# A change to a kernel

A Trainium2 kernel in raw Bass. Each change is traced through the code before it is run; then its result is given, and at the end why.

## The inputs

From the reference program:

~~~python
D_MODEL = 1024
BATCH = 1
SEQ = 256
DEPTH = 2
CHUNK = 64
N_MIXERS = 2
RMS_EPS = 1e-6
SWA_WINDOW = 128
SWA_CHUNKS = SWA_WINDOW // CHUNK
A_HEADS = 16
A_KV_HEADS = 4
A_GROUP = A_HEADS // A_KV_HEADS
A_HEAD_DIM = 64
A_Q_DIM = A_HEADS * A_HEAD_DIM
A_KV_DIM = A_KV_HEADS * A_HEAD_DIM
A_QKV_DIM = A_Q_DIM + 2 * A_KV_DIM
B_QK_HEADS = 8
B_V_HEADS = 16
B_HEAD_DIM = 128
B_QK_DIM = B_QK_HEADS * B_HEAD_DIM
B_V_DIM = B_V_HEADS * B_HEAD_DIM
B_CONV_DIM = 2 * B_QK_DIM + B_V_DIM
B_IN_DIM = B_CONV_DIM + B_V_DIM + 2 * B_V_HEADS
CONV_WIDTH = 4
D_FF_DENSE = 2816
N_EXPERTS = 8
TOP_K = 2
D_FF_EXPERT = 3584
kernel_name = 'hybrid_swa_sink_gdn_moe_trunk'
_drawn_inputs = setup_inputs
def setup_inputs(seed: int = 0) -> dict:
    key = jax.random.key(seed)
    ks = jax.random.split(key, 24)
    n_a = (DEPTH + 1) // 2
    n_b = DEPTH // 2
    f32 = jnp.float32
    def w(k, shape, fan_in):
        return jax.random.normal(k, shape, f32) * (fan_in ** -0.5)
    dt = jnp.exp(jax.random.uniform(ks[9], (n_b, B_V_HEADS), f32, np.log(1e-3), np.log(1e-1)))
    return {
        'x': jax.random.normal(ks[0], (BATCH, SEQ, D_MODEL), f32),
        'norm_g': 1.0 + 0.02 * jax.random.normal(ks[1], (DEPTH, 2, D_MODEL), f32),
        'final_norm_g': 1.0 + 0.02 * jax.random.normal(ks[2], (D_MODEL,), f32),
        'attn_w_qkv': w(ks[3], (n_a, D_MODEL, A_QKV_DIM), D_MODEL),
        'attn_b_qkv': 0.02 * jax.random.normal(ks[4], (n_a, A_QKV_DIM), f32),
        'attn_sinks': 0.5 * jax.random.normal(ks[5], (n_a, A_HEADS), f32),
        'attn_w_o': w(ks[6], (n_a, A_Q_DIM, D_MODEL), A_Q_DIM),
        'dn_w_in': w(ks[7], (n_b, D_MODEL, B_IN_DIM), D_MODEL),
        'dn_conv_w': w(ks[8], (n_b, CONV_WIDTH, B_CONV_DIM), CONV_WIDTH),
        'dn_a_log': jnp.log(jax.random.uniform(ks[10], (n_b, B_V_HEADS), f32, 1.0, 16.0)),
        'dn_dt_bias': dt + jnp.log(-jnp.expm1(-dt)),
        'dn_norm_g': 1.0 + 0.02 * jax.random.normal(ks[11], (n_b, B_HEAD_DIM), f32),
        'dn_w_o': w(ks[12], (n_b, B_V_DIM, D_MODEL), B_V_DIM),
        'ffn_w_gate': w(ks[13], (n_a, D_MODEL, D_FF_DENSE), D_MODEL),
        'ffn_w_up': w(ks[14], (n_a, D_MODEL, D_FF_DENSE), D_MODEL),
        'ffn_w_down': w(ks[15], (n_a, D_FF_DENSE, D_MODEL), D_FF_DENSE),
        'moe_w_router': w(ks[16], (n_b, D_MODEL, N_EXPERTS), D_MODEL),
        'moe_w_gate': w(ks[17], (n_b, N_EXPERTS, D_MODEL, D_FF_EXPERT), D_MODEL),
        'moe_w_up': w(ks[18], (n_b, N_EXPERTS, D_MODEL, D_FF_EXPERT), D_MODEL),
        'moe_w_down': w(ks[19], (n_b, N_EXPERTS, D_FF_EXPERT, D_MODEL), D_FF_EXPERT),
    }
def setup_inputs(seed=0):
    import zlib
    import numpy as np
    out = dict(_drawn_inputs(seed))
    spreads = {}
    factors = {}
    for name, (base, spread) in spreads.items():
        noise = np.random.default_rng([zlib.crc32(name.encode()), seed]).standard_normal(out[name].shape)
        drawn = base * np.exp(spread * noise) if base else spread * noise
        out[name] = jnp.asarray(drawn.astype(out[name].dtype))
    for name, factor in factors.items():
        out[name] = (out[name] * factor).astype(out[name].dtype)
    return out
~~~

## The kernel

This version passes the check below. Parts that the changes do not touch are left out, as marked.

~~~python
from contextlib import ExitStack
import numpy as np
import concourse.bass as bass
from concourse import mybir
ALU = mybir.AluOpType
ACT = mybir.ActivationFunctionType
F32 = mybir.dt.float32
F32R = mybir.dt.float32r
I32 = mybir.dt.int32
U32 = mybir.dt.uint32
AX_X = mybir.AxisListType.X
P = 128
SEQ = 256
TB = SEQ // P
D = 1024
KT = D // P
EPS = 1e-6
CHUNK = 64
NCH = SEQ // CHUNK
HEADS, KV_HEADS, HD = 16, 4, 64
QKV = (HEADS + 2 * KV_HEADS) * HD
PAIRS = HEADS // 2
# ... lines 23 to 25 left out
VH = 16
GROUPS = 4
GH = VH // GROUPS
# ... lines 29 to 54 left out
def alibi():
# ... lines 56 to 58 left out
    first = a.copy()
    first[:, :, :CHUNK] = -BIG
    return np.ascontiguousarray(np.stack([first, a]).astype(np.float32).reshape(2, P, PAIRS * P))
def trunk(nc, x, norm_g, final_norm_g, w_qkv, b_qkv, sinks, w_o, w_in, conv_w, a_log, dt_bias, dn_norm_g,
# ... lines 63 to 65 left out
    bank = [b[:, :] for b in psum]
# ... lines 67 to 73 left out
    xhi = at("xhi", 2048, 96, F32R)
    xlo = at("xlo", 2048, 104, F32R)
# ... lines 76 to 78 left out
    S = at("S", GH * BH, 131.875)[:, :].rearrange("p (h d) -> p h d", h=GH)
# ... lines 80 to 82 left out
    qT = at("qT", HEADS * SEQ, W0 + 24)[0:HD, :].rearrange("p (n h q) -> p n h q", n=NCH, h=HEADS)
    kT = at("kT", KV_HEADS * (CHUNK + SEQ), W0 + 40)[0:HD, :].rearrange("p (h t) -> p h t", h=KV_HEADS)
# ... lines 85 to 98 left out
    onhi = at("onhi", 4 * SEQ, W0 + 20, F32R)
    onlo = at("onlo", 4 * SEQ, W0 + 24, F32R)
    prj_v = at("prj_v", TB * 512, W0 + 4)[:, :].rearrange("p (b d) -> p b d", b=TB)
    attnT, wT = eight("attnT", 28), eight("wT", 32)
    cvall = at("cvall", 8 * SEQ, W0 + 36)[:, :].rearrange("p (n f) -> p n f", n=8)
# ... lines 104 to 125 left out
    hTf = at("hTf", KT * SEQ, W0 + 34)[:, :].rearrange("p (k t) -> p k t", k=KT)
# ... lines 127 to 162 left out
    with ExitStack() as ctx:
        def sem(name):
            if name not in sems:
                sems[name] = ctx.enter_context(nc.semaphore(name))
            return sems[name]
        landed = [sem(f"panel_landed{n}") for n in range(RAW)]
        hi_ready, lo_ready, panel_used = sem("hi_ready"), sem("lo_ready"), sem("panel_used")
# ... lines 170 to 196 left out
        PROJ, WO = {}, {}
# ... lines 198 to 202 left out
                n0, half = 2 * QK_DIM + m // 4 * V_DIM + g * 512, m % 2
                panels.append((w_in[half * 512:half * 512 + 512, n0:n0 + 512].rearrange("(k p) n -> p k n", p=P), 4))
        def out_panel(g, h):
            WO[g, h] = len(panels)
            panels.append((dn_w_o[g * 512:g * 512 + 512, h * 512:h * 512 + 512].rearrange("(k p) n -> p k n", p=P), 4))
        for m in range(6):
            project_panel(0, m)
        LIST = []
        for g in range(GROUPS):
            LIST.append(len(panels))
# ... lines 213 to 220 stand in the diff
        EP = FFE // 256 * 3
        assert EP % RAW == 0 and EP % SPLIT == 0
        HEAD = 8
        B_MOE = P_MOE + HEAD
        G1, U1, D0, G2, U2, D1, G3, U3, D2, GN, UN, D3 = 0, 4, 8, 12, 16, 20, 24, 26, 28, 32, 36, 40
        D3_LAST = GN
        def slot(t, n, ring):
            return t[:, (n % ring) * PANEL:(n % ring + 1) * PANEL]
        class Split:
            def __init__(self, one):
                self.one, self.n = one, 0
            def upto(self, n):
                while self.n <= min(n, P_MOE - 1):
                    self.one(self.n, self.n)
                    self.n += 1
        def last_turn(engine):
# ... lines 237 to 245 stand in the diff
            tile = (2 * g + t) if t < 2 else (8 + 2 * g + t - 2) if t < 4 else (16 + 4 * g + t - 4)
            return convw_v[:, w, tile:tile + 1]
        def group_part(g):
            return oall[g % 2]
        def head_src(f):
            b_ = bank[f % 4][0:HD, :]
            return b_.rearrange("p (h t) -> p h t", h=2) if f < 2 else b_.rearrange("p (h n q) -> p h n q", h=2, n=NCH)
        def head_dst(f):
            if f < 2:
                return kT[:, 2 * f:2 * f + 2, CHUNK:]
# ... lines 256 to 258 left out
        def _(sp):
# ... lines 260 to 284 left out
            sp.wait_ge(sem("x_ready"), 2)
# ... lines 286 to 289 left out
            sp.wait_ge(sem("o_done"), TB * GROUPS)
# ... lines 291 to 340 left out
        def _(pool):
# ... lines 342 to 375 left out
            def off_diagonal(g, lv):
                o = off0 if lv % 2 else off1
                if lv >= 3:
                    pool.wait_ge(sem("P_psum"), (g * (LEVELS - 1) + lv - 2) * 2)
                m_ = tb_(f"level{lv}").unsqueeze(1).broadcast_to([P, 8, P])
                pool.tensor_tensor(o, A, m_, ALU.mult).then_inc(sem("off_ready"), 1)
            for g in range(GROUPS):
# ... lines 383 to 397 left out
                for lv in range(3, LEVELS):
                    off_diagonal(g, lv)
# ... lines 400 to 404 left out
                if g + 1 < GROUPS:
# ... lines 406 to 412 left out
        def _(act):
# ... lines 414 to 418 left out
            def hi(n, v):
# ... lines 420 to 422 left out
                act.copy(slot(whi, n, SPLIT), slot(raw, n, RAW)).then_inc(hi_ready, 1)
            hi_panels = Split(hi)
            def split_hi(norm):
                for j in range(4):
                    act.wait_ge(sem("hT_psum"), 4 * norm + j + 1)
                    for k in range(2 * j, 2 * j + 2):
                        i = act.activation(xhi[:, k * SEQ:(k + 1) * SEQ], bank[j][:, k % 2 * SEQ:(k % 2 + 1) * SEQ],
# ... lines 430 to 445 left out
            act.copy(vsh[HD:P, 0, :], qkv[0:HD, 0, QKV - 256:])
            act.copy(vsh[0:HD, 1, :], qkv[HD:P, 0, QKV - 256:])
            act.copy(vsh[HD:P, 1, :], qkv[0:HD, 1, QKV - 256:]).then_inc(sem("vsh_ready"), 1)
            hi_panels.upto(4)
            def heads_sb(f0, f1, step):
                for f in range(f0, f1, step):
                    act.wait_ge(sem("head_psum"), f + 1)
                    act.copy(head_dst(f), head_src(f)).then_inc(sem("head_sb"), 1)
# ... lines 454 to 466 left out
            def probs_T(n):
# ... lines 468 to 470 left out
                for h in range(2):
                    i = act.copy(pT[:, 4 * h:4 * h + 4, :], bank[h].rearrange("p (j c) -> p j c", j=4))
                i.then_inc(sem("pT_ready"), 1)
            def attended_hi(n):
                act.wait_ge(sem("oT_psum"), n + 1)
                o_ = bank[2 + n % 2].rearrange("p (j t) -> p j t", j=PAIRS)
                act.copy(xhi[:, :].rearrange("p (j t) -> p j t", j=PAIRS)[:, :, n * CHUNK:(n + 1) * CHUNK], o_)\
# ... lines 478 to 493 left out
            for c in range(FCH + 1):
                if c < FCH:
# ... lines 496 to 503 left out
                    act.copy(hhi[:, :], bank[2]).then_inc(sem("hhi_ready"), 1)
# ... lines 505 to 507 left out
            act.copy(hhi[:, 0:256], wba[:, :]).then_inc(sem("wba_hi"), 1)
# ... lines 509 to 511 left out
            act.copy(hid[0:2 * VH, 0:SEQ], bank[4][0:2 * VH, 0:SEQ]).then_inc(sem("baT_ready"), 1)
# ... lines 513 to 522 left out
            def gate_sums():
                act.wait_ge(sem("gsum_psum"), 1)
                act.activation(egc, bank[5][:, 0:32], ACT.Exp)
                act.copy(gc, bank[5][:, 0:32]).then_inc(sem("gate_act"), 1)
                act.wait_ge(sem("gate_dve"), 3)
                act.activation(etail, etail, ACT.Exp).then_inc(sem("gate_act"), 1)
            def four(n):
                return bank[n].rearrange("p (n f) -> p n f", n=4)
            def projected(g, part):
                act.wait_ge(panel_used, PROJ[g, 2 * part + 1] + 1)
                for b in range(TB):
                    i = act.activation((group_part(g), prj_v)[part][:, b, :], bank[6 + b], ACT.Copy, scale=rs[:, b:b + 1])
                i.then_inc(sem(("prj_qk_ready", "prj_v_ready")[part]), 1)
# ... lines 536 to 542 stand in the diff
                hi_panels.upto(P_IN + 2 * part + 4)
                if part == 1:
                    gate_sums()
            hi_panels.upto(LIST[0] + 1)
            for g in range(GROUPS):
                more = g + 1 < GROUPS
                def ahead(place):
                    hi_panels.upto(LIST[g] + AHEAD[g][place] - 1)
                for t in range(8):
                    if t % 4 == 0:
                        act.wait_ge(sem("ch_psum"), 2 * g + t // 4 + 1)
                    act.activation(cvall[:, t, :], conv_src(t), ACT.Copy, scale=tap(g, t, 3)).then_inc(sem("tap_ready"), 1)
                act.wait_ge(sem("z_scaled"), g + 1)
# ... lines 556 to 567 left out
                for b in range(TB):
                    i = act.copy(qk[:, 4 * b:4 * b + 4, :], four(4 + b))
# ... lines 570 to 578 left out
                for b in range(TB):
                    i = act.copy(qkT[:, 4 * b:4 * b + 4, :], four(b))
                i.then_inc(sem("qkT_ready"), 1)
                act.wait_ge(sem("qdT_psum"), g + 1)
                for b in range(TB):
                    i = act.copy(qdecT[:, 4 * b:4 * b + 4, :], four(4 + b))
                i.then_inc(sem("qdT_ready"), 1)
                ahead(2)
                for lv in range(1, LEVELS):
                    u = g * (LEVELS - 1) + lv - 1
                    for b in range(TB):
                        act.wait_ge(sem("P_psum"), 2 * u + b + 1)
                        act.copy(Pm[:, 4 * b:4 * b + 4, :], four(2 + b)).then_inc(sem("P_ready"), 1)
                    if lv < LEVELS - 1:
                        v_ = g * (LEVELS - 2) + lv - 1
                        for b in range(TB):
                            act.wait_ge(sem("T_psum"), 2 * v_ + b + 1)
                            act.copy(T[:, 4 * b:4 * b + 4, :], four(b)).then_inc(sem("T_ready"), 1)
                    if more and lv == 1:
                        projected(g + 1, 1)
                    ahead(2 + lv)
                act.wait_ge(sem("wT_psum"), g + 1)
                for b in range(TB):
                    i = act.copy(wT[:, 4 * b:4 * b + 4, :], four(4 + b))
                i.then_inc(sem("wT_ready"), 1)
                for b in range(TB):
                    act.wait_ge(sem("v_psum"), g * TB + b + 1)
                    act.copy(vnew, bank[2].rearrange("p (h d) -> p h d", h=GH)).then_inc(sem("v_ready"), 1)
# ... lines 607 to 613 left out
            outputs_hi(GROUPS - 1)
            hi_panels.upto(P_MOE - 1)
            for j in range(4):
                act.wait_ge(sem("hT_psum"), 13 + j)
                act.copy(hTf[:, 2 * j:2 * j + 2, :], bank[j].rearrange("p (k t) -> p k t", k=2)).then_inc(sem("hTf_ready"), 1)
            for b in range(TB):
                act.wait_ge(sem("h2_ready"), b + 1)
                act.copy(h2hi[:, b, :], H3[:, b, :]).then_inc(sem("h2hi_ready"), 1)
            def ehi(n, done):
                act.wait_ge(landed[n % RAW], done * (16 * EP // RAW) + 16 * (n // RAW + 1))
                act.wait_ge(panel_used, done * EP + (n - SPLIT + 1))
                act.copy(slot(whi, n, SPLIT), slot(raw, n, RAW)).then_inc(hi_ready, 1)
# ... lines 626 to 630 left out
            def hidden_hi(u, wide_):
                act.wait_ge(sem("ehT_psum"), u + 1)
                for h in range(2 if wide_ else 1):
                    i = act.copy(ehhi[:, h * 512:(h + 1) * 512], bank[6 + h])
                i.then_inc(sem("ehhi_ready"), 1)
            def picked_rows(done):
                for h in range(2):
                    act.wait_ge(sem("pick_psum"), done + (h + 1))
                    act.copy(picked[:, h * 512:(h + 1) * 512], bank[6 + h]).then_inc(sem("picked_ready"), 1)
            def gathered_hi(done):
                for h in range(2):
                    act.wait_ge(sem("gath_psum"), done + (h + 1))
                    act.copy(xhi[:, h * 512:(h + 1) * 512], bank[6 + h]).then_inc(sem("gxhi_ready"), 1)
            def output_hi(used):
                act.wait_ge(panel_used, used)
                for h in range(2):
                    i = act.copy(yhi[:, h * 512:(h + 1) * 512], bank[4 + h])
                i.then_inc(sem("yhi_ready"), 1)
            def body(it, last):
# ... lines 650 to 662 left out
                act.copy(selT[:, :], bank[6][:, 0:256]).then_inc(sem("selT_ready"), 1)
# ... lines 664 to 702 left out
        def _(dve):
# ... lines 704 to 708 left out
            def lo(n, v):
                dve.wait_ge(hi_ready, v + 1)
                dve.tensor_tensor(slot(wlo, n, SPLIT), slot(raw, n, RAW), slot(whi, n, SPLIT).bitcast(F32),
                                  ALU.subtract).then_inc(lo_ready, 1)
            lo_panels = Split(lo)
            def norm(n, g_, h_):
# ... lines 715 to 719 left out
                dve.wait_ge(sem("rs_ready"), n + 1 + 3 * GROUPS)
# ... lines 721 to 724 left out
            def split_lo(norm):
                for j in range(4):
                    dve.wait_ge(sem("xhi_ready"), 4 * norm + j + 1)
                    for k in range(2 * j, 2 * j + 2):
                        s_ = slice(k * SEQ, (k + 1) * SEQ)
                        i = dve.scalar_tensor_tensor(out=xlo[:, s_], in0=bank[j][:, k % 2 * SEQ:(k % 2 + 1) * SEQ],
                                                     scalar=gcol[:, norm * KT + k:norm * KT + k + 1],
                                                     in1=xhi[:, s_].bitcast(F32), op0=ALU.mult, op1=ALU.subtract)
                    i.then_inc(sem("xlo_ready"), 1)
            def add_y(used, nth):
                for h in range(2):
# ... lines 736 to 739 left out
                    i.then_inc(sem("x_ready"), 1)
# ... lines 741 to 749 left out
            for c in range(3):
# ... lines 751 to 754 left out
                for b in range(TB):
                    s_ = slice(QKV_COLS[c], QKV_COLS[c] + 512)
# ... lines 757 to 768 left out
            def largest(n):
# ... lines 770 to 779 left out
                dve.tensor_tensor(es[n], sink8, mx[n], ALU.subtract).then_inc(sem("max_ready"), 1)
# ... lines 781 to 792 left out
            def attended_lo(n):
                dve.wait_ge(sem("oThi_ready"), n + 1)
                x3 = xlo[:, :].rearrange("p (j t) -> p j t", j=PAIRS)[:, :, n * CHUNK:(n + 1) * CHUNK]
                h3 = xhi[:, :].bitcast(F32).rearrange("p (j t) -> p j t", j=PAIRS)[:, :, n * CHUNK:(n + 1) * CHUNK]
                dve.tensor_tensor(x3, bank[2 + n % 2].rearrange("p (j t) -> p j t", j=PAIRS), h3, ALU.subtract)\
# ... lines 798 to 814 left out
            for c in range(FCH + 1):
                if c < FCH:
# ... lines 817 to 819 left out
                    for b in range(TB):
                        s_ = slice(b * 256, b * 256 + 256)
# ... lines 822 to 826 left out
                    dve.tensor_tensor(hlo[:, :], bank[2], hhi[:, :].bitcast(F32), ALU.subtract)\
# ... lines 828 to 832 left out
            dve.tensor_tensor(hlo[:, 0:256], wba[:, :], hhi[:, 0:256].bitcast(F32), ALU.subtract).then_inc(sem("wba_lo"), 1)
# ... lines 834 to 836 left out
            for b in range(TB):
                i = dve.tensor_scalar(ba[:, b * 32:(b + 1) * 32], bank[4][:, SEQ + b * 32:SEQ + (b + 1) * 32], rs[:, b:b + 1], None, ALU.mult)
# ... lines 839 to 856 left out
            dve.tensor_tensor(etail, bank[5][:, 32:64], gc, ALU.subtract).then_inc(sem("gate_dve"), 1)
# ... lines 858 to 860 left out
            dve.wait_ge(loads, 48)
            w3 = wr.rearrange("p (k e) -> p k e", k=KT)
            dve.tensor_tensor(w3, w3, gcol[:, 3 * KT:4 * KT].unsqueeze(2).broadcast_to([P, KT, NE]), ALU.mult)
            dve.memset(ranks[:, :], 0.0).then_inc(sem("router_ready"), 1)
            def z_scaled(g):
                dve.wait_ge(panel_used, PROJ[g, 5] + 1)
                dve.wait_ge(sem("ch_psum"), 2 * g + 1)
                for b in range(TB):
                    i = dve.tensor_scalar(group_part(g)[:, b, :], bank[6 + b], rs[:, b:b + 1], None, ALU.mult)
                i.then_inc(sem("z_scaled"), 1)
            def outputs_lo(g):
# ... lines 872 to 878 stand in the diff
                    s_ = X[:, b, h * 512:(h + 1) * 512]
                    i = dve.tensor_tensor(s_, s_, bank[first_bank(b, h)], ALU.add)
                return i
            def conv_taps(g, half):
                for w in (2, 1, 0):
                    s_ = 3 - w
                    for t in range(4 * half, 4 * half + 4):
                        if w == 2:
                            dve.wait_ge(sem("tap_ready"), 8 * g + t // 2 * 2 + 2)
                        i = dve.scalar_tensor_tensor(out=cvall[:, t, s_:], in0=conv_src(t)[:, 0:SEQ - s_],
                                                     scalar=tap(g, t, w), in1=cvall[:, t, s_:], op0=ALU.mult, op1=ALU.add)
                    if w:
                        link(i)
                i.then_inc(sem("conv_ready"), 1)
            lo_panels.upto(LIST[0] + 1)
            z_scaled(0)
            for g in range(GROUPS):
                def ahead(place):
                    lo_panels.upto(LIST[g] + AHEAD[g][place] - 1)
                conv_taps(g, 0)
                if g:
                    outputs_lo(g - 1)
# ... lines 901 to 906 stand in the diff
                for b in range(TB):
                    col = gc[:, b * VH + g * GH:b * VH + g * GH + GH].unsqueeze(2).broadcast_to([P, GH, P])
                    i = dve.tensor_tensor(E[:, 4 * b:4 * b + 4, :], bank[b].rearrange("p (n f) -> p n f", n=4), col, ALU.subtract)
                link(i)
                i = dve.scalar_tensor_tensor(out=E, in0=E, scalar=-1.0, in1=E, op0=ALU.mult, op1=ALU.min)
                i.then_inc(sem("dec_ready"), 1)
                dve.wait_ge(sem("qk_ready"), g + 1)
                dve.wait_ge(sem("rs_ready"), 3 + 3 * g + 1)
                r3 = r8.rearrange("p (b n) -> p b n", b=TB)
                link(dve.tensor_scalar(r3[:, :, 0:2], r3[:, :, 0:2], BH ** -0.5, None, ALU.mult))
                dve.tensor_tensor(qk, qk, r8.unsqueeze(2).broadcast_to([P, 8, P]), ALU.mult).then_inc(sem("qkn_ready"), 1)
                dve.wait_ge(sem("back_psum"), 2 * g + 2)
                for b in range(TB):
                    be = beta[:, b * VH + g * GH:b * VH + g * GH + GH].unsqueeze(2).broadcast_to([P, GH, P])
# ... lines 921 to 928 stand in the diff
                def shared(b, m):
                    kk = bank[2 + b].rearrange("p (k m f) -> p k m f", k=2, m=2)[:, :, m, :]
                    return kk.unsqueeze(2).broadcast_to([P, 2, 2, P])
                def by_pairs(t, b):
                    return t[:, 4 * b:4 * b + 4, :].rearrange("p (k r) f -> p k r f", r=2)
                for b in range(TB):
                    i = dve.tensor_tensor(by_pairs(A, b), shared(b, 1), by_pairs(EB, b), ALU.mult)
                i.then_inc(sem("A_ready"), 1)
                dve.wait_ge(sem("A_ready"), g + 1)
                level0 = tb_("level0").unsqueeze(1).broadcast_to([P, GH, P])
                eye = ident.unsqueeze(1).broadcast_to([P, GH, P])
# ... lines 940 to 947 left out
                for b in range(TB):
                    dve.wait_ge(sem("TT0_psum"), 2 * g + b + 1)
                    dve.tensor_tensor(TT[:, 4 * b:4 * b + 4, :], eye, bank[b].rearrange("p (n f) -> p n f", n=4), ALU.subtract)\
                        .then_inc(sem("TT0_ready"), 1)
                for b in range(TB):
                    t_ = T[:, 4 * b:4 * b + 4, :]
                    dve.tensor_tensor(t_, eye, t_, ALU.subtract).then_inc(sem("T1_ready"), 1)
                ahead(2)
                for lv in range(1, LEVELS):
                    u = g * (LEVELS - 1) + lv - 1
                    for b in range(TB):
                        dve.wait_ge(sem("dTT_psum"), 2 * u + b + 1)
                        t_ = TT[:, 4 * b:4 * b + 4, :]
                        if lv == 1:
# ... lines 962 to 969 stand in the diff
                        dve.wait_ge(sem("s_psum"), g + 1)
                        dve.tensor_copy(S, bank[3].rearrange("p (h d) -> p h d", h=GH)).then_inc(sem("S_ready"), 1)
                    elif g + 1 < GROUPS:
                        z_scaled(g + 1)
                    dve.wait_ge(sem("rs_ready"), 3 + 3 * g + 2 + b)
                    o3 = otmp[b][:, :].rearrange("p (h d) -> p h d", h=GH)
                    link(dve.tensor_tensor(o3, bank[b].rearrange("p (h d) -> p h d", h=GH),
                                           r8[:, 4 * b:4 * b + 4].unsqueeze(2).broadcast_to([P, GH, BH]), ALU.mult))
                    z_ = group_part(g)[:, b, :]
                    dve.wait_ge(sem("zg_ready"), g + 1)
                    dve.tensor_tensor(z_, z_, otmp[b][:, :], ALU.mult).then_inc(sem("o_done"), 1)
                    if b == 0:
# ... lines 982 to 989 stand in the diff
            i.then_inc(sem("ms_ready"), 1)
            dve.memset(selT[:, :].bitcast(F32), 0.0).then_inc(sem("selT_ready"), 1)
            for h in range(2):
                i = dve.memset(bank[4 + h], 0.0)
            i.then_inc(sem("zeroed"), 1)
            dve.wait_ge(gain_loaded, 16)
            dve.wait_ge(sem("rs_ready"), 4 + 3 * GROUPS)
            for b in range(TB):
                dve.scalar_tensor_tensor(out=H3[:, b, :], in0=X[:, b, :], scalar=rs[:, b:b + 1], in1=gain3[:, :],
                                         op0=ALU.mult, op1=ALU.mult).then_inc(sem("h2_ready"), 1)
            for b in range(TB):
                dve.wait_ge(sem("h2hi_ready"), b + 1)
                i = dve.tensor_tensor(h2lo[:, b, :], H3[:, b, :], h2hi[:, b, :].bitcast(F32), ALU.subtract)
            i.then_inc(sem("h2lo_ready"), 1)
            def elo(n, done):
                dve.wait_ge(hi_ready, done * EP + (n + 1))
                dve.tensor_tensor(slot(wlo, n, SPLIT), slot(raw, n, RAW), slot(whi, n, SPLIT).bitcast(F32),
                                  ALU.subtract).then_inc(lo_ready, 1)
            def hidden(u, used, wide_):
                dve.wait_ge(sem("esil_ready"), u + 1)
                dve.wait_ge(panel_used, used)
                for h in range(2 if wide_ else 1):
                    s_ = slice(h * 512, (h + 1) * 512)
                    i = dve.tensor_tensor(ehid[:, s_], bank[2 + h], esil[:, s_], ALU.mult)
                i.then_inc(sem("ehid_ready"), 1)
            def hidden_lo(u, wide_):
                dve.wait_ge(sem("ehhi_ready"), u + 1)
                for h in range(2 if wide_ else 1):
                    s_ = slice(h * 512, (h + 1) * 512)
                    i = dve.tensor_tensor(ehlo[:, s_], bank[6 + h], ehhi[:, s_].bitcast(F32), ALU.subtract)
# ... lines 1020 to 1024 left out
            def gathered_lo(done):
                for h in range(2):
                    dve.wait_ge(sem("gxhi_ready"), done + (h + 1))
                    s_ = slice(h * 512, (h + 1) * 512)
                    dve.tensor_tensor(xlo[:, s_], bank[6 + h], xhi[:, s_].bitcast(F32), ALU.subtract)\
                        .then_inc(sem("gxlo_ready"), 1)
            def output_lo(it):
                dve.wait_ge(sem("yhi_ready"), it + 1)
                for h in range(2):
                    s_ = slice(h * 512, (h + 1) * 512)
                    i = dve.tensor_tensor(ylo[:, s_], bank[4 + h], yhi[:, s_].bitcast(F32), ALU.subtract)
# ... lines 1036 to 1106 left out
            link(dve.tensor_tensor(e2[:, 0:2], t3[:, :, 1], t3[:, :, 0], ALU.subtract))
# ... lines 1108 to 1126 left out
            for b in range(TB):
                s_ = slice(b * NE, (b + 1) * NE)
                i = dve.tensor_scalar(cmb[:, b, 1:NE + 1], oh1[:, s_], gt[:, b:b + 1], None, ALU.mult)
            link(i)
            for b in range(TB):
                s_ = slice(b * NE, (b + 1) * NE)
# ... lines 1133 to 1151 left out
        def _(pe):
            def triple(ps, lhs_hi, lhs_lo, n, cols, start, stop):
                wh, wl = slot(whi, n, SPLIT)[:, cols], slot(wlo, n, SPLIT)[:, cols]
                pe.matmul(ps, lhs_hi, wh, start=start, stop=False)
                pe.matmul(ps, lhs_hi, wl, start=False, stop=False)
                return pe.matmul(ps, lhs_lo, wh, start=False, stop=stop)
            def xT(k, b):
                s_ = slice(k * SEQ + b * P, k * SEQ + (b + 1) * P)
                return xhi[:, s_], xlo[:, s_]
            def use(n):
                pe.wait_ge(lo_ready, n + 1)
            def wide_panel(n, half, outs):
                use(n)
                for b in range(TB):
                    for k in range(4):
# ... lines 1167 to 1169 left out
                        i = triple(outs[b], *xT(kt, b), n, slice(k * 512, (k + 1) * 512), kt == 0, kt == KT - 1)
                i.then_inc(panel_used, 1)
                return n + 1
            def narrow_panel(n, outs, norm=None):
                use(n)
                for b in range(TB):
                    for k in range(KT):
                        if norm is not None and b == 0 and k % 2 == 0:
                            pe.wait_ge(sem("xlo_ready"), 4 * norm + k // 2 + 1)
                        i = triple(outs[b], *xT(k, b), n, slice(k * 256, (k + 1) * 256), k == 0, k == KT - 1)
                i.then_inc(panel_used, 1)
                return n + 1
            def row_half(n, b, lhs, first, last):
                use(n)
                for k in range(2):
                    for h in range(2):
                        i = triple(bank[4 + 2 * b + h], *lhs(k, b), n, slice(k * 1024 + h * 512, k * 1024 + (h + 1) * 512),
                                   first and k == 0, last and k == 1)
                return i
            def last_rows(n, lhs):
                use(n)
                for h in range(2):
                    for b in range(TB):
                        for k in range(2):
                            i = triple(bank[4 + 2 * b + h], *lhs(k, b), n, slice(k * 1024 + h * 512, k * 1024 + (h + 1) * 512),
# ... lines 1195 to 1202 left out
            def transposed(h_, norm):
                for j in range(4):
                    if norm == 0:
                        pe.wait_ge(x_late if j >= 2 else x_loaded, 16)
                    else:
                        pe.wait_ge(sem("x_ready"), 2 * (norm - 1) + j // 2 + 1)
                    for kk in range(2):
                        for b in range(TB):
                            k = 2 * j + kk
                            i = pe.transpose(bank[j][:, kk * SEQ + b * P:kk * SEQ + (b + 1) * P],
                                             h_[:, b, k * P:(k + 1) * P], ident)
                    i.then_inc(sem("hT_psum"), 1)
            def keep_clock(count, o_):
                for _ in range(count):
                    pe.matmul(o_, spare[:, 0:P], spare[:, :], start=True, stop=True)
            pe.wait_ge(sem("spare_ready"), 1)
            keep_clock(10, bank[7])
# ... lines 1220 to 1224 left out
            keep_clock(14, bank[7])
            def heads_T(f0, f1):
                for f in range(f0, f1):
                    if f >= 4:
                        pe.wait_ge(sem("head_sb"), f - 3)
                    for m in range(2):
                        col = (HEADS + 2 * f + m) * HD if f < 2 else (2 * f - 4 + m) * HD
                        for b in range(TB):
                            i = pe.transpose(bank[f % 4][0:HD, m * SEQ + b * P:m * SEQ + (b + 1) * P],
# ... lines 1234 to 1245 left out
            def scores(n_, j0, j1):
                if n_ >= 2:
                    pe.wait_ge(sem("score_sb"), n_ - 1)
                for j in range(j0, j1):
                    o_ = bank[6 - 2 * (n_ % 2) + j // 4][:, j % 4 * P:(j % 4 + 1) * P]
                    i = pe.matmul(o_, qT[:, n_, 2 * j:2 * j + 2, :].rearrange("p h q -> p (h q)"),
# ... lines 1252 to 1298 left out
            def hT(k, b):
                s_ = slice(k * SEQ + b * P, k * SEQ + (b + 1) * P)
                return hhi[:, s_], hlo[:, s_]
            for c in range(FCH + 1):
# ... lines 1303 to 1308 left out
                if c < FCH:
                    pe.wait_ge(sem("hid_ready"), c + 1)
                    for k in range(2):
                        for b in range(TB):
                            i = pe.transpose(bank[2][:, k * SEQ + b * P:k * SEQ + (b + 1) * P],
# ... lines 1314 to 1316 left out
            def beta_decay():
                pe.wait_ge(sem("xlo_ready"), 12)
                pe.wait_ge(sem("wba_lo"), 1)
                o_ = bank[4][0:2 * VH, 0:SEQ]
                for k in range(KT):
                    s_, x_ = slice(k * 2 * VH, (k + 1) * 2 * VH), slice(k * SEQ, (k + 1) * SEQ)
                    pe.matmul(o_, hhi[:, s_], xhi[:, x_], start=k == 0, stop=False)
                    pe.matmul(o_, hlo[:, s_], xhi[:, x_], start=False, stop=False)
                    i = pe.matmul(o_, hhi[:, s_], xlo[:, x_], start=False, stop=k == KT - 1)
                i.then_inc(sem("baT_psum"), 1)
            def beta_decay_T():
                pe.wait_ge(sem("baT_ready"), 1)
                for b in range(TB):
                    i = pe.transpose(bank[4][:, SEQ + b * 2 * VH:SEQ + (b + 1) * 2 * VH], hid[0:2 * VH, b * P:(b + 1) * P],
                                     ident[0:2 * VH, 0:2 * VH])
                i.then_inc(sem("ba_psum"), 1)
            def gate_sums():
                pe.wait_ge(sem("gate_dve"), 2)
                pe.wait_ge(tab_loaded, 16)
                for m, name in enumerate(("tri", "ones")):
                    i = pe.matmul(bank[5][:, m * 32:(m + 1) * 32], tb_(name), g32, start=True, stop=True)
                i.then_inc(sem("gsum_psum"), 1)
            def project(g, i):
                m, b = divmod(i, 2)
                nn = PROJ[g, m]
# ... lines 1342 to 1348 stand in the diff
                if b == 0:
                    use(nn)
                if m < 2:
                    for k in range(KT):
                        if g == 0 and i == 0 and k % 2 == 0:
                            pe.wait_ge(sem("xlo_ready"), 8 + k // 2 + 1)
                        i_ = triple(bank[6 + b][:, m * 256:(m + 1) * 256], *xT(k, b), nn, slice(k * 256, (k + 1) * 256),
                                    k == 0, k == KT - 1)
                else:
                    for k in range(4):
                        kt = m % 2 * 4 + k
                        i_ = triple(bank[6 + b], *xT(kt, b), nn, slice(k * 512, (k + 1) * 512), kt == 0, kt == KT - 1)
                if b == 1:
                    i_.then_inc(panel_used, 1)
            def output(g, i, o_):
                h, b = divmod(i, 2)
                nn = WO[g, h]
                if b == 0:
# ... lines 1367 to 1385 stand in the diff
            def outputs_T(g):
                pe.wait_ge(sem("o_done"), TB * (g + 1))
                for f in range(2):
                    for kk in range(2):
                        for b in range(TB):
                            i = pe.transpose(bank[f][:, kk * SEQ + b * P:kk * SEQ + (b + 1) * P],
                                             group_part(g)[:, b, (2 * f + kk) * P:(2 * f + kk + 1) * P], ident)
                    i.then_inc(sem("on_psum"), 1)
            for i in range(12):
                if i == 4:
                    keep_clock(15, bank[0])
                project(0, i)
                if i == 1:
                    beta_decay()
                if i == 2:
                    beta_decay_T()
                if i == 7:
                    gate_sums()
            pe.wait_ge(sem("gate_act"), 4)
            for g in range(GROUPS):
                done = [0]
                def filling(place):
                    for k in range(done[0], FILLED[g][place]):
# ... lines 1409 to 1415 stand in the diff
                            project(g + 1, k if k < 4 else k - 2 if k < 10 else k - 4)
                    done[0] = max(done[0], FILLED[g][place])
                for half in range(2):
                    pe.wait_ge(sem(("prj_qk_ready", "prj_v_ready")[half]), g + 1)
                    for t in range(4 * half, 4 * half + 4):
                        src = (group_part(g), prj_v)[half]
                        for b in range(TB):
                            i = pe.transpose(conv_src(t)[:, b * P:(b + 1) * P], src[:, b, t % 4 * P:(t % 4 + 1) * P], ident)
                    i.then_inc(sem("ch_psum"), 1)
# ... lines 1425 to 1436 stand in the diff
                        i = pe.transpose(bank[4 + b][:, t * P:(t + 1) * P], cvall[:, t, b * P:(b + 1) * P], ident)
                i.then_inc(sem("back_psum"), 1)
                filling(2)
                pe.wait_ge(sem("gm_ready"), g + 1)
                if g:
                    pe.wait_ge(sem("onlo_ready"), 2 * g)
                for b in range(TB):
                    i = pe.matmul(bank[b], tb_("ones"), gm[:, 4 * b:4 * b + 4, :], start=True, stop=True)
                i.then_inc(sem("R_psum"), 1)
                pe.wait_ge(sem("convs_ready"), 2 * g + 2)
                for t in range(4):
# ... lines 1448 to 1479 left out
                for lv in range(1, LEVELS):
                    u = g * (LEVELS - 1) + lv - 1
                    o = off0 if lv % 2 else off1
                    pe.wait_ge(sem("off_ready"), u + 1)
                    for b in range(TB):
                        if lv == 1:
# ... lines 1486 to 1492 left out
                    filling(6 + lv)
                    for b in range(TB):
                        pe.wait_ge(sem("P_ready"), 2 * u + b + 1)
                        if lv > 1:
                            pe.wait_ge(sem("T_ready"), 2 * (g * (LEVELS - 2) + lv - 2) + b + 1)
# ... lines 1498 to 1503 left out
                    if lv < LEVELS - 1:
# ... lines 1505 to 1516 left out
                for b in range(TB):
                    pe.wait_ge(*((sem("S_ready"), g + 1) if b else (sem("wT_ready"), g + 1)))
                    for h in range(GH):
                        o_ = bank[2][:, h * P:(h + 1) * P]
                        m = 4 * b + h
                        i = pe.matmul(o_, TT[:, m, :], vb[:, m, :], start=True, stop=b == 0)
                        if b:
                            i = pe.matmul(o_, wT[:, m, :], S[:, h, :], start=False, stop=True)
                    i.then_inc(sem("v_psum"), 1)
                    pe.wait_ge(sem("v_ready"), g * TB + b + 1)
                    if b == 0:
                        for h in range(GH):
                            i = pe.matmul(bank[3][:, h * P:(h + 1) * P], ktail[:, h, :], vnew[:, h, :], start=True, stop=True)
                        i.then_inc(sem("s_psum"), 1)
                    for h in range(GH):
                        o_ = bank[b][:, h * P:(h + 1) * P]
                        m = 4 * b + h
                        i = pe.matmul(o_, attnT[:, m, :], vnew[:, h, :], start=True, stop=b == 0)
# ... lines 1535 to 1547 stand in the diff
                if k % 2 == 0:
                    pe.wait_ge(sem("hTf_ready"), k // 2 + 1)
                for b in range(TB):
                    i = pe.matmul(bank[6 + b][:, 0:NE], hTf[:, k, b * P:(b + 1) * P], wr[:, k * NE:(k + 1) * NE],
                                  start=k == 0, stop=k == KT - 1)
            i.then_inc(sem("logit_psum"), 1)
            keep_clock(28, bank[1])
            pe.wait_ge(sem("masks_ready"), 1)
            pe.matmul(bank[0][:, 0:3 * NE], tb_("tri"), own, start=True, stop=False)
            pe.matmul(bank[0][:, 0:3 * NE], tb_("ones"), earlier, start=False, stop=True).then_inc(sem("rank_psum"), 1)
            keep_clock(5, bank[1])
            pe.wait_ge(sem("h2lo_ready"), 1)
            def gxT(k):
                return xhi[:, k * P:(k + 1) * P], xlo[:, k * P:(k + 1) * P]
            def gate_up(n0, done, first, end):
                for j in range(first, end):
# ... lines 1564 to 1566 left out
                    for k in range(2):
                        kt = 2 * i + k
                        for h in range(2):
                            at_ = k * 1024 + h * 512
                            last = triple(bank[2 * m + h], *gxT(kt), n, slice(at_, at_ + 512), kt == 0, kt == KT - 1)
                    last.then_inc(panel_used, 1)
            def gate_up_half(n0, done, first, end):
                for j in range(first, end):
# ... lines 1575 to 1577 left out
                    for k in range(4):
                        kt = 4 * i + k
                        last = triple(bank[2 * m], *gxT(kt), n, slice(k * 512, (k + 1) * 512), kt == 0, kt == KT - 1)
                    last.then_inc(panel_used, 1)
            def down(n0, done, u, m0, m1, first, last):
                pe.wait_ge(sem("ehlo_ready"), u + 1)
                for m in range(m0, m1):
                    n = n0 + m
                    pe.wait_ge(lo_ready, done * EP + (n + 1))
                    for k in range(2):
                        s_ = slice((2 * m + k) * P, (2 * m + k + 1) * P)
                        for h in range(2):
                            i = triple(bank[4 + h], ehhi[:, s_], ehlo[:, s_], n, slice(k * 1024 + h * 512, k * 1024 + (h + 1) * 512),
# ... lines 1591 to 1597 left out
            def pick(tokens):
                pe.wait_ge(sem("sel_ready"), tokens + 1)
                for h in range(2):
                    s_ = slice(h * 512, (h + 1) * 512)
# ... lines 1602 to 1605 left out
            def gather(done):
                for h in range(2):
                    pe.wait_ge(sem("picked_ready"), done + (h + 1))
                    for k in range(4):
                        d_ = slice((4 * h + k) * P, (4 * h + k + 1) * P)
                        i = pe.transpose(bank[6 + h][:, k * P:(k + 1) * P], picked[:, d_], ident)
                    i.then_inc(sem("gath_psum"), 1)
            def scatter(k):
                b, h = divmod(k, 2)
                s_, t_ = slice(h * 512, (h + 1) * 512), selT[:, b * P:(b + 1) * P]
# ... lines 1616 to 1657 left out
            keep_clock(4, bank[1])
            gather(0)
            keep_clock(6, bank[1])
# ... lines 1661 to 1678 left out
def kernel(**inputs):
# ... lines 1680 to 1691 left out
    args.append(nc.dram_tensor("out_0_dram", (1, SEQ, D), F32, kind="ExternalOutput").ap())
# ... lines 1693 to 1695 left out
~~~

## The check

Each version is built for the chip and then run in the instruction-level simulator with its race detector on. The run must end, and the outputs must be finite and agree with the reference within bounds. A version can fail by a data race, a semaphore race, a deadlock, NaN or inf, wrong values, a read of memory that it has not written, or a refusal by the build. The simulator fills memory that was never written with NaN and refuses most reads of bytes that still belong to an earlier tile.

## Change 1, to the kernel above

~~~diff
--- before.py
+++ after.py
@@ -213,8 +213,10 @@
             for m in range(6):
                 if g + 1 < GROUPS:
                     project_panel(g + 1, m)
-                if g and m in (1, 3):
-                    out_panel(g - 1, m // 2)
+                if g == 1 and m in (1, 3):
+                    out_panel(0, m // 2)
+                if g == GROUPS - 1 and m < 4:
+                    out_panel(1 + m // 2, m % 2)
         for h in range(2):
             out_panel(GROUPS - 1, h)
         P_MOE = len(panels)
@@ -237,9 +239,11 @@
             again = engine.value_load(npass[0:1, 0:1], min_val=0, max_val=1)
             return again * NE + (NE - 1)
         FILLED = ((2, 3, 4, 5, 6, 7, 7, 8, 9, 10, 11, 12, 12, 12), (2, 3, 4, 5, 6, 8, 9, 10, 11, 12, 13, 14, 15, 16),
-                  (2, 3, 4, 5, 6, 8, 9, 10, 11, 12, 13, 14, 15, 16), (0, 0, 1, 2, 3, 4, 4, 4, 4, 4, 4, 4, 4, 4))
-        AHEAD = ((4, 5, 6, 6, 7, 7, 8, 8, 9, 9), (4, 5, 6, 7, 8, 8, 9, 9, 10, 11), (4, 5, 6, 7, 8, 8, 9, 9, 10, 11),
-                 (3, 3, 4, 4, 4, 4, 4, 4, 4, 4))
+                  (2, 3, 4, 5, 6, 7, 7, 8, 9, 10, 11, 12, 12, 12), (2, 2, 3, 4, 5, 6, 6, 6, 6, 6, 6, 6, 6, 6))
+        AHEAD = ((4, 5, 6, 6, 7, 7, 8, 8, 9, 9), (4, 5, 6, 7, 8, 8, 9, 9, 10, 11), (4, 5, 6, 6, 7, 7, 8, 8, 9, 9),
+                 (4, 4, 5, 5, 6, 6, 6, 6, 6, 6))
+        def gated(g):
+            return (xhi[:, 0:4 * SEQ], xlo[:, 0:4 * SEQ]) if g == GROUPS - 2 else (onhi[:, :], onlo[:, :])
         def conv_src(t):
             return bank[(4, 5, 2, 3)[t // 2]][:, t % 2 * SEQ:(t % 2 + 1) * SEQ]
         def tap(g, t, w):
@@ -536,7 +540,7 @@
             def outputs_hi(g):
                 for f in range(2):
                     act.wait_ge(sem("on_psum"), 2 * g + f + 1)
-                    act.copy(onhi[:, f * 512:(f + 1) * 512], bank[f]).then_inc(sem("onhi_ready"), 1)
+                    act.copy(gated(g)[0][:, f * 512:(f + 1) * 512], bank[f]).then_inc(sem("onhi_ready"), 1)
             for part in range(2):
                 hi_panels.upto(P_IN + 2 * part + 3)
                 projected(0, part)
@@ -872,7 +876,8 @@
                 for f in range(2):
                     dve.wait_ge(sem("onhi_ready"), 2 * g + f + 1)
                     s_ = slice(f * 512, (f + 1) * 512)
-                    dve.tensor_tensor(onlo[:, s_], bank[f], onhi[:, s_].bitcast(F32), ALU.subtract).then_inc(sem("onlo_ready"), 1)
+                    hi_, lo_ = gated(g)
+                    dve.tensor_tensor(lo_[:, s_], bank[f], hi_[:, s_].bitcast(F32), ALU.subtract).then_inc(sem("onlo_ready"), 1)
             def add_outputs(g, h, first_bank):
                 dve.wait_ge(panel_used, WO[g, h] + 1)
                 for b in range(TB):
@@ -901,6 +906,8 @@
                 else:
                     lo_panels.upto(LIST[0] + 2)
                 conv_taps(g, 1)
+                if g == GROUPS - 1:
+                    add_outputs(1, 0, lambda b, h: 6 + b).then_inc(sem("outputs_added"), 1)
                 dve.wait_ge(sem("qk_squares"), g + 1)
                 dve.tensor_reduce(ss8, qkT, AX_X, ALU.add).then_inc(sem("qk_sums"), 1)
                 dve.wait_ge(sem("R_psum"), g + 1)
@@ -921,8 +928,10 @@
                     i = dve.tensor_tensor(vb[:, 4 * b:4 * b + 4, :], bank[2 + b].rearrange("p (n f) -> p n f", n=4), be, ALU.mult)
                 i.then_inc(sem("vb_ready"), 1)
                 ahead(0)
-                if g:
-                    add_outputs(g - 1, 0, lambda b, h: 6 + b).then_inc(sem("outputs_added"), 1)
+                if g == 1:
+                    add_outputs(0, 0, lambda b, h: 6 + b).then_inc(sem("outputs_added"), 1)
+                if g == GROUPS - 1:
+                    add_outputs(1, 1, lambda b, h: 6 + b).then_inc(sem("outputs_added"), 1)
                 ahead(1)
                 dve.wait_ge(sem("EB_ready"), g + 1)
                 dve.wait_ge(sem("kk_psum"), g + 1)
@@ -962,8 +971,10 @@
                             dve.wait_ge(sem("TT0_ready"), 2 * g + b + 1)
                         dve.tensor_tensor(t_, t_, bank[4 + b].rearrange("p (n f) -> p n f", n=4), ALU.subtract)\
                             .then_inc(sem("TT_ready"), 1)
-                    if g and lv == 3:
-                        add_outputs(g - 1, 1, lambda b, h: 6 + b).then_inc(sem("outputs_added"), 1)
+                    if g == 1 and lv == 3:
+                        add_outputs(0, 1, lambda b, h: 6 + b).then_inc(sem("outputs_added"), 1)
+                    if g == GROUPS - 1 and lv == 1:
+                        add_outputs(2, 0, lambda b, h: 6 + b).then_inc(sem("outputs_added"), 1)
                     ahead(2 + lv)
                 for b in range(TB):
                     if b == 0:
@@ -982,8 +993,9 @@
                         ahead(9)
             outputs_lo(GROUPS - 1)
             lo_panels.upto(P_MOE - 1)
+            add_outputs(GROUPS - 2, 1, lambda b, h: 6 + b)
             for h in range(2):
-                add_outputs(GROUPS - 1, h, lambda b, h: 4 + 2 * b + h).then_inc(sem("x_ready"), 1)
+                add_outputs(GROUPS - 1, h, lambda b, h: 2 + 2 * b + h).then_inc(sem("x_ready"), 1)
             dve.wait_ge(sem("x_ready"), 6)
             for b in range(TB):
                 i = dve.tensor_tensor_reduce(H3[:, b, :], X[:, b, :], X[:, b, :], 1.0, 0.0, ALU.mult, ALU.add, ms[:, b:b + 1])
@@ -1342,7 +1354,7 @@
                 if i == 0 and g:
                     pe.wait_ge(sem("z_scaled"), g)
                 if i in (4, 8):
-                    if g < 2:
+                    if g != 2:
                         pe.wait_ge(sem(("prj_qk_ready", "prj_v_ready")[i // 4 - 1]), g + 1)
                     else:
                         pe.wait_ge(sem("outputs_added"), 2 * (g - 2) + i // 4)
@@ -1367,19 +1379,21 @@
                     use(nn)
                 for k in range(4):
                     s_ = slice(k * SEQ + b * P, k * SEQ + (b + 1) * P)
-                    i_ = triple(o_, onhi[:, s_], onlo[:, s_], nn, slice(k * 512, (k + 1) * 512), k == 0, k == 3)
+                    i_ = triple(o_, gated(g)[0][:, s_], gated(g)[1][:, s_], nn, slice(k * 512, (k + 1) * 512), k == 0, k == 3)
                 if b == 1:
                     i_.then_inc(panel_used, 1)
             def output_between(g, i):
                 if i == 0:
                     pe.wait_ge(sem("onlo_ready"), 2 * g + 2)
-                    if g + 2 < GROUPS:
-                        pe.wait_ge(sem("prj_qk_ready"), g + 3)
+                    if g == 0:
+                        pe.wait_ge(sem("prj_qk_ready"), 3)
+                    elif g == 1:
+                        pe.wait_ge(sem("z_scaled"), GROUPS)
                     else:
-                        pe.wait_ge(sem("z_scaled"), g + 2)
+                        pe.wait_ge(sem("outputs_added"), 4)
                 if i == 2:
-                    if g + 2 < GROUPS:
-                        pe.wait_ge(sem("prj_v_ready"), g + 3)
+                    if g == 0:
+                        pe.wait_ge(sem("prj_v_ready"), 3)
                     else:
                         pe.wait_ge(sem("outputs_added"), 2 * g + 1)
                 output(g, i, bank[6 + i % 2])
@@ -1409,7 +1423,9 @@
                         if g == 0:
                             project(1, k)
                         elif g == GROUPS - 1:
-                            output_between(g - 1, k)
+                            output_between(1 + k // 4, k % 4)
+                        elif g == 2:
+                            project(3, k)
                         elif k in (4, 5, 10, 11):
                             output_between(g - 1, k - 4 if k < 6 else k - 8)
                         else:
@@ -1425,12 +1441,9 @@
                 filling(0)
                 if g == GROUPS - 1:
                     pe.wait_ge(sem("z_scaled"), GROUPS)
-                    keep_clock(5, bank[6])
                 if g:
                     outputs_T(g - 1)
                 filling(1)
-                if g == GROUPS - 1:
-                    keep_clock(14, bank[6])
                 pe.wait_ge(sem("convs_ready"), 2 * g + 1)
                 for t in range(4):
                     for b in range(TB):
@@ -1535,13 +1548,14 @@
                         if b:
                             i = pe.matmul(o_, qdecT[:, m, :], S[:, h, :], start=False, stop=True)
                     i.then_inc(sem("o_psum"), 1)
-            pe.wait_ge(sem("outputs_added"), 2 * (GROUPS - 1))
-            keep_clock(14, bank[6])
+            output_between(GROUPS - 2, 2)
             outputs_T(GROUPS - 1)
-            keep_clock(4, bank[6])
+            output_between(GROUPS - 2, 3)
             pe.wait_ge(sem("onlo_ready"), 2 * GROUPS)
+            pe.wait_ge(sem("S_ready"), GROUPS)
+            pe.wait_ge(sem("v_ready"), TB * GROUPS)
             for i in range(4):
-                output(GROUPS - 1, i, bank[4 + 2 * (i % 2) + i // 2])
+                output(GROUPS - 1, i, bank[2 + 2 * (i % 2) + i // 2])
             transposed(X, 3)
             pe.wait_ge(sem("router_ready"), 1)
             for k in range(KT):
~~~

### Trace

1. Diff, in order.
 - Panel list: WO(0,*) stays in the second list; WO(1,0), WO(1,1) move to the fourth, ahead of WO(2,0), WO(2,1).
 - FILLED and AHEAD rows 2 and 3 change. New `gated(g)` gives xhi/xlo[0:1024] for g=2, else onhi/onlo.
 - `outputs_hi`, `outputs_lo` and `output` go through `gated`.
 - DVE adds move: (1,0) after conv_taps(3,1), (1,1) after ahead(0) of g=3, (2,0) at lv 1 of g=3, and (2,1) after the loop with no increment. The (3,h) adds read banks 2+2b+h.
 - `project`: wait chosen by `g != 2`. `output_between`: new waits. `filling`: new mapping.
 - Four keep_clock calls go from the loop and tail, with the wait `outputs_added >= 6`. The tail gains waits on S_ready and v_ready and uses banks 2 to 5.

2. Panel order against use order. The lists hold 6, 8, 6 and 4 panels, after the first 6 and before the last 2. That makes 32, where 6+6+8+8+2+2 was also 32, so P_MOE keeps its value. PE in g=1 uses project(2,0..3), WO(0,0), project(2,4..7), WO(0,1), project(2,8..11), which matches the list. In g=2 k=0..11 gives project(3,k), six panels. In g=3 k=0..5 gives (1,0..3),(2,0),(2,1), and the tail gives (2,2),(2,3). Orders agree.

3. Can the splits stall? EP = 42 must divide by SPLIT, whose value is left out; the passing rows fit 3. Row 2 ends at AHEAD 9, so indices 0..2 of the fourth list are split before g=3. Place 0 of g=3 asks for index 3, which with SPLIT 3 needs index 0 used; filling(0) has k=0,1, which does that. Place 2 asks for index 4, needing k=3, done by filling(3). Place 4 asks for index 5, needing k=5, done by filling(5). Row 1 of the passing code asks for no earlier progress than this, since its place 1 already needs filling(2) and its place 2 filling(4). No stall is seen.

4. outputs_added counts. (0,0) gives 1 and (0,1) gives 2. In g=3, (1,0) gives 3, (1,1) gives 4 and (2,0) gives 5. Waits: project(2,4) needs 1, project(2,8) needs 2, output_between(1,2) needs 3, output_between(2,0) needs 4, output_between(2,2) needs 5. Each value is reachable by exactly one add.

5. Is there a cycle in g=3? DVE's add (1,0) waits for panel index 0, finished in filling(0). PE's k=2 sits in filling(2) and needs 3; DVE issues that add before its R_psum wait, so it is not behind PE. Add (1,1) needs k=3 in filling(3), whose place is in unprinted lines. k=4 in filling(4) needs value 4. The old row had output_between(2,2) in filling(4) waiting for an add at this same DVE place, so DVE can get there; the new part is that ahead(0) now waits for hi of index 3. ACT's lines from the qkT copy to ahead(2) are printed and contain no ahead(0), so it comes before that copy. Add (2,0) needs k=5 in filling(5), before the level loop. No cycle appears in the printed lines.

6. project(3,4) now waits for prj_qk_ready >= 4 and project(3,8) for prj_v_ready >= 4. Row 2 equals row 0, where project(1,4) and project(1,8) wait the same way. k=7 is in filling(7), ACT's `projected(g + 1, 1)` follows at lv 1, and k=8 is in filling(8). The bank 6/7 reads are closed by these waits.

7. Does outputs_hi(2) overwrite xhi while projections read it? The last reader is project(3,11) in g=2. PE issues outputs_T(2) afterwards, and ACT waits on its on_psum. The PSUM and TensorE pages of the Trainium skill state that matmuls complete in program order, so the increment covers those reads. xlo is written after onhi_ready, hence later still. The next writer, gathered_hi, follows PE's tail. For onhi(1), its reads at k=0..3 precede outputs_T(3). These bytes are safe, as far as unprinted address lines allow.

8. Banks 6/7 in g=3. output(1,0) waits `z_scaled` 4, so DVE's read of both banks is over. i=2 waits 3; the next round waits 4; tail i=2 waits 5. Bank 6+i%2 agrees with add's 6+b. The removed keep_clock calls wrote bank 6 and carried no increment.

9. Tail banks. Output i=0..3 goes to banks 2, 4, 3, 5. The adds read 2+2b+h: h=0 reads 2 and 4, h=1 reads 3 and 5, which agrees. Bank 2's reader is ACT's vnew copy, closed by v_ready 8; bank 3's is DVE's S copy, closed by S_ready 4. `transposed(X, 3)` writes banks 2 and 3 at x_ready 6, after both adds. Banks 0 and 1 are closed by onlo_ready 8. The logits in banks 6/7 follow hTf_ready, behind x_ready.

10. What orders X? Each add is `tensor_tensor(s_, s_, bank...)`, reading and writing `X[:, b, h*512:(h+1)*512]`. Column half 0: (1,0) increments to 3, PE waits 3, then produces (2,0), for which DVE waits on panel_used; ordered. (2,0) increments to 5, PE waits 5 in output_between(2,2), then makes output(3,*); ordered. Half 1: (0,1) gives 2, PE waits 2 in project(2,8); (1,1) gives 4, PE waits 4 before (2,*); both ordered.

11. Half 1, last pair. `add_outputs(GROUPS - 2, 1, ...)` has no increment. Then (3,0) waits panel_used WO[3,0]+1 and touches columns 0:512; (3,1) waits WO[3,1]+1 and reads columns 512:1024 that (2,1) wrote. PE's tail waits are outputs_added 5, o_done 8, onlo_ready 8, S_ready 4 and v_ready 8, every one incremented by DVE before (2,1) or by another engine. None depends on (2,1). The former PE wait on outputs_added 6, which tied (2,1) to the last outputs, is gone. The only self wait, `x_ready` 6, stands after (3,1).

12. Does DVE queue order close it? The Vector page of the Trainium skill says the DRAIN does not make a same-engine read-after-write safe and a semaphore is needed, although it adds that one intervening DVE op removed the staleness on the chip. Here two ops of (3,0) intervene, so values would likely be right. A detector working by semaphore order would still see an unordered write and read. The kernel's own code treats such pairs as needing order even at distance: conv_taps calls `link(i)` between passes where the same tile recurs four instructions later, A_ready and TT0_ready are self waits, and so is x_ready 6. The (2,1) to (3,1) pair has none.

13. Weighing: indices, counts, banks and the xhi reuse hold in the printed lines. The one open place is X[:, b, 512:1024] between the unsignalled add (2,1) and add (3,1). It is unordered on every schedule, so a data race is the expected first failure. The doubt is whether the detector accepts in-order DVE instructions with others between.

Verdict before the run: it fails with a data race (chance of passing: 23 in 100).

### Result

The version failed with a data race.

~~~text
RaceCondition: Single-core race (core 0)
READ(X_54) without proper synchronization with prior op WRITE(X_54) which is DVE instruction #474, but this READ is only synchronized with DVE instructions through #473.
Prior Instruction I-3258 : DVE TensorTensor wait:S[panel_used]>=73 out=[dt.float32@X_54_set+512:[[2048, 128], [1, 512]]] in=[dt.float32@X_54_set+512:[[2048, 128], [1, 512]], dt.float32@bank6_set:[[512, 128], [1, 512]]] op=AluOpType.add 
Current Instruction I-3264 : DVE TensorTensor wait:S[panel_used]>=75 out=[dt.float32@X_54_set+512:[[2048, 128], [1, 512]]] in=[dt.float32@X_54_set+512:[[2048, 128], [1, 512]], dt.float32@bank3_set:[[512, 128], [1, 512]]] op=AluOpType.add 
~~~

## Why change 1 failed

Another version passed the same check. Against the failing version:

~~~diff
--- before.py
+++ after.py
@@ -993,7 +993,8 @@
                         ahead(9)
             outputs_lo(GROUPS - 1)
             lo_panels.upto(P_MOE - 1)
-            add_outputs(GROUPS - 2, 1, lambda b, h: 6 + b)
+            add_outputs(GROUPS - 2, 1, lambda b, h: 6 + b).then_inc(sem("outputs_added"), 1)
+            dve.wait_ge(sem("outputs_added"), 2 * (GROUPS - 1))
             for h in range(2):
                 add_outputs(GROUPS - 1, h, lambda b, h: 2 + 2 * b + h).then_inc(sem("x_ready"), 1)
             dve.wait_ge(sem("x_ready"), 6)
~~~

The hunk `add_outputs(GROUPS - 2, 1, lambda b, h: 6 + b)` leaves the last g=2 add without an increment. I-3258 is its b=0 half: it waits for `panel_used` 73, reads bank6 and writes X columns 512 to 1023. I-3264 is `add_outputs(GROUPS - 1, 1, ...)` at b=0: it waits for 75, reads bank3 (2+0+1) and reads those same columns.

Panel use 75 comes from PE. PE's tail waits reach only earlier DVE increments, so the message finds DVE ordered through #473, while the write is #474. In the earlier kernel this add raised `outputs_added` to 6, and PE waited for `2 * (GROUPS - 1)` before the last outputs. That wait was removed.

The repair adds the increment, 5 to 6, and `dve.wait_ge(sem("outputs_added"), 2 * (GROUPS - 1))` before the next adds. This is a real completion order, so it cures the fault.

The deciding rule is in the message and in the Trainium skill's VectorE page: queue order does not make a same-engine read-after-write safe; a semaphore does. That page also measured that one intervening DVE op removes the staleness. Three intervene here, so on its evidence only the checker objects; a chip was not run.

The trace in hindsight. Step 11 decided it: it found the missing increment, and that no PE tail wait depends on (2,1). The message confirms that pair. Its list of PE's tail waits is incomplete: `output` also calls `use(nn)`, which waits for `lo_ready`. DVE issues every one of those splits by `lo_panels.upto(P_MOE - 1)`, before (2,1), so the conclusion stands.

Step 12 undercounts: "two ops of (3,0) intervene". Between the reported write and read stand (2,1) at b=1 and (3,0) at b=0 and b=1, three ops. Its cited use of `link(i)` rests on a helper whose body is left out.

The panel counts, the `outputs_added` values 1 to 5 and the tail banks 2 to 5 recount correctly. Step 3 infers SPLIT as 3 from rows, as the constant is left out. Steps 5 and 7 lean partly on unprinted lines.

The result settles that in-order DVE adds with others between are still refused. The repaired version's pass settles, for the simulator, the stall, cycle and xhi reuse doubts.

To carry over. When adds into one buffer are moved or a cross-engine wait is removed, check for each successive pair on VectorE over the same columns that an increment that covers the earlier one is still waited for, directly or through another engine such as PE, or that an explicit drain stands between, before the later read.
